# A change to a kernel

A Trainium2 kernel in Tile. Each change is traced through the code before it is run; then its result is given, and at the end why.

## The inputs

From the reference program:

~~~python
D_MODEL = 2048
BATCH = 1
SEQ = 512
DEPTH = 2
MIX_WIDTH = D_MODEL
EPS = 1e-6
BLOCK = 128
NEG = -1e30
SWA_WIDTH = MIX_WIDTH // 2
SWA_HEAD_DIM = 64
SWA_Q_HEADS = SWA_WIDTH // SWA_HEAD_DIM
SWA_KV_HEADS = 2
SWA_GROUP = SWA_Q_HEADS // SWA_KV_HEADS
WINDOW = 128
MLA_WIDTH = MIX_WIDTH - SWA_WIDTH
MLA_V_DIM = 128
MLA_HEADS = MLA_WIDTH // MLA_V_DIM
MLA_NOPE_DIM = 128
MLA_ROPE_DIM = 64
MLA_QK_DIM = MLA_NOPE_DIM + MLA_ROPE_DIM
Q_LORA_RANK = 384
KV_LORA_RANK = 256
ROPE_THETA = 10000.0
A_Q = SWA_Q_HEADS * SWA_HEAD_DIM
A_KV = SWA_KV_HEADS * SWA_HEAD_DIM
A_GATE = SWA_WIDTH
B_GATE = MLA_WIDTH
IN_WIDTH = A_Q + 2 * A_KV + A_GATE + Q_LORA_RANK + KV_LORA_RANK + MLA_ROPE_DIM + B_GATE
DEPTH_2 = 1
N_META = 16
SB_HEADS = 8
SB_HEAD_DIM = D_MODEL // 16
SB_WIDTH = SB_HEADS * SB_HEAD_DIM
POOL_WINDOWS = (2, 4, 8, 16)
POOL_GROUPS = len(POOL_WINDOWS)
POOL_WIDTH = D_MODEL // 2
POOL_GROUP_DIM = POOL_WIDTH // POOL_GROUPS
Q_BLOCK = 128
RMS_EPS = 1e-6
def setup_inputs(seed=0):
    out = dict(first_inputs(seed))
    for name, value in second_inputs(seed + 1).items():
        if name != "x":
            out[name + "_2"] = value
    return out
def setup_inputs(seed=0):
    import zlib
    import numpy as np
    out = dict(_drawn_inputs(seed))
    spreads = {}
    factors = {'attn_norm_g': 6.916,
     'swa_sinks': 3.745,
     'q_a_norm_g': 8.0,
     'kv_a_norm_g': 8.0,
     'meta_tokens_2': 4.388,
     'norm_gain_2': 5.622,
     'final_gain_2': 2.845}
    for name, (base, spread) in spreads.items():
        noise = np.random.default_rng([zlib.crc32(name.encode()), seed]).standard_normal(out[name].shape)
        drawn = base * np.exp(spread * noise) if base else spread * noise
        out[name] = __import__('jax').numpy.asarray(drawn.astype(out[name].dtype))
    for name, factor in factors.items():
        out[name] = (out[name] * factor).astype(out[name].dtype)
    return out
~~~

## The kernel

This version passes the check below. Parts that the changes do not touch are left out, as marked.

~~~python
import math
from collections import deque
from contextlib import ExitStack
import numpy as np
import concourse.bass as bass
import concourse.tile as tile
from concourse import mybir
from concourse.masks import make_identity
from concourse._compat import with_exitstack
F32 = mybir.dt.float32
F32R = mybir.dt.float32r
AF = mybir.ActivationFunctionType
ALU = mybir.AluOpType
AX = mybir.AxisListType
P = 128
S = 512
NB = S // P
DM = 2048
NC = DM // P
DEPTH = 2
EPS = 1e-6
NEG = -1e30
NM = 16
W = S + NM
HW_ = W // 2
NPAIR = 8
NHEAD = 8
SB = 8
MLA_SCALE = 192.0 ** -0.5
SB_SCALE = 128.0 ** -0.5
SLOPES = [2.0 ** (-8.0 * (h + 1) / 16.0) for h in range(16)]
POOL_W = (2, 4, 8, 16)
GRP = 3
NSLOT = 76
M2 = NM // 2
GPLAIN = 6
PRE = 4
EARLYT = 4
HEADS = {("ga", 0): 0, ("ga", 2): 1, ("ga", 4): 2, ("ga", 6): 3, ("pu", 1): 4, ("pu", 3): 5, ("pu", 5): 6, ("pu", 7): 7}
HN = S // 2
NPLAIN = 4
NSPILL = 8
SUMPAIRS = 38
NSIDE = 3
TP_WAIT = 4000
def _order1():
    seq = [("cq", 0), ("cq", 1), ("cq", 2), ("ckv", 0), ("ckv", 1), ("kr", 0)]
    for p in range(4):
        seq += [("pa", p), ("gb", 2 * p), ("pb", p), ("pc", p), ("gb", 2 * p + 1)]
    seq += [("ka", 0), ("va", 0), ("qa", 0)]
    for i in range(1, NPAIR):
        seq += [("qa", i), ("ga", i - 1)]
    return seq + [("ga", NPAIR - 1)]
def _order2():
    seq = [("gp", i) for i in range(8)]
    for g in range(4):
        seq += [("u", 2 * g), ("u", 2 * g + 1), ("k", 2 * g), ("k", 2 * g + 1), ("pw", g)]
    for kind, n in (("q", SB), ("v", SB), ("ma", NC), ("mp", NC), ("ga", SB), ("pu", NC), ("au", NC)):
        seq += [(kind, i) for i in range(n)]
    return seq
def _plain(kind, i):
    return kind == "ga" or kind == "gp" and i < GPLAIN
SEQ1 = _order1()
SEQ2 = _order2()
WCOLS = 1024
V_ATTN_G = 0
V_QA_G = V_ATTN_G + DEPTH * NC
V_KV_G = V_QA_G + DEPTH * 3
V_FIN1 = V_KV_G + DEPTH * 2
V_NORM2 = V_FIN1 + NC
V_PSC = V_NORM2 + NC
V_FIN2 = V_PSC + 8
V_SINK = V_FIN2 + NC
V_N = V_SINK + DEPTH * 16
C_COS = 0
C_SIN = C_COS + S
C_DELTA = C_SIN + S
C_DIAG = C_DELTA + 256
C_MASKB = C_DIAG + S
C_NTRI = C_MASKB + S
C_NTRIM = C_NTRI + P
C_NONE = C_NTRIM + P
C_WIN = C_NONE + P
C_ROWM = C_WIN + 240
C_N = C_ROWM + 8
@with_exitstack
def trunk_kernel(ctx, tc, xT, w_in, w_qkv, w_out, w_in2, w_pool, w_aup, w_pup, w_out2, metaT, vec, cst, outT):
    nc = tc.nc
    const = ctx.enter_context(tc.tile_pool(name="const", bufs=1))
    slots = ctx.enter_context(tc.tile_pool(name="slots", bufs=NSLOT))
    wp = ctx.enter_context(tc.tile_pool(name="wp", bufs=3))
    small = ctx.enter_context(tc.tile_pool(name="small", bufs=4))
    psum = ctx.enter_context(tc.tile_pool(name="psum", bufs=1, space=bass.MemoryType.PSUM))
    nc.scalar.preload_act_table_set("natural_log_exp_and_others")
    def slot(name, dt=F32, cols=S):
        t = slots.tile([P, W], dt, tag="s", name=name)
        return t[:, :cols]
    def ps_mm(name, cols=S):
        return psum.tile([P, S], F32, tag="mm", name=name, bufs=4)[:, :cols]
    def ps_at(name, cols=S):
        return psum.tile([P, S], F32, tag="at", name=name, bufs=4)[:, :cols]
    def f32(t):
        return t.bitcast(F32)
    def tt(out, a, b, op):
        nc.vector.tensor_tensor(out, a, b, op)
    def stt(out, a, s, b, op0, op1):
        nc.vector.scalar_tensor_tensor(out, a, s, b, op0, op1)
    def act(out, x, func, bias=0.0, scale=1.0, accum_out=None):
        if accum_out is None:
            nc.scalar.activation(out, x, func, bias=bias, scale=scale)
        else:
            nc.scalar.activation(out, x, func, bias=bias, scale=scale, accum_out=accum_out)
    def halves(t):
        return t.rearrange("p (h c) -> p h c", h=2)
    def real(t):
        return halves(t)[:, :, M2:]
    def split(src, name, cols=S, hi=None, lo=None):
        if hi is None:
            hi = slot(name + "h", F32R, cols)
            lo = slot(name + "l", F32R, cols)
        nc.scalar.copy(hi, src)
        tt(lo, src, f32(hi), ALU.subtract)
        return hi, lo
    clock = [0.0]
    def mm(out, a, b, start, stop, passes=1):
        clock[0] += passes * max(b.free_size() / 2.4, 53.0) + 3.0
        last_pe[0] = nc.tensor.matmul(out, a, b, start=start, stop=stop, skip_group_check=True).ins
    def transp(out, x):
        clock[0] += 110.0
        nc.tensor.transpose(out, x, ident)
    def mm3(out, ah, al, bh, bl, start, stop):
        mm(out, ah, bh, start, False)
        mm(out, ah, bl, False, False)
        mm(out, al, bh, False, stop)
    def mm2(out, a, bh, bl, start, stop):
        mm(out, a, bh, start, False)
        mm(out, a, bl, False, stop)
    vecs = const.tile([P, V_N], F32, name="vecs")
    nc.scalar.dma_start(vecs, vec)
    ident = const.tile([P, P], F32, name="ident")
    make_identity(nc, ident)
    ones = const.tile([P, P], F32, name="ones")
    nc.vector.memset(ones, 1.0)
    ones_r = const.tile([P, P], F32R, name="ones_r")
    nc.vector.tensor_copy(ones_r, ones)
    def vcol(i):
        return vecs[:, i:i + 1]
    wq = deque()
    wready = deque()
    def w_raw(src, n, tag="wr", bufs=3):
        raw = wp.tile([P, WCOLS], F32, tag=tag, name=tag, bufs=bufs)[:, :n]
        nc.sync.dma_start(raw, src)
        return raw
    def load_w_dma():
        src, n = wq.popleft()
        return w_raw(src, n), n
# ... lines 157 to 159 left out
    def plan_sums(pairs):
        assert len(pairs) <= SUMPAIRS
        for p in range(0, len(pairs), 2):
            ops = []
            for k in range(p, min(p + 2, len(pairs))):
                a11, a12, a21, a22 = pairs[k]
                ops += [(wsd[k, 0], a21, 0), (wsd[k, 1], a21, 0)]
            for k in range(p, min(p + 2, len(pairs))):
                a11, a12, a21, a22 = pairs[k]
                ops += [(wsd[k, 0], a22, 1), (wsd[k, 1], a11, 1)]
            presum.extend(ops)
    def behind_pe(ins):
        tc.add_manual_dep(ins.ins, last_pe[0].name, mybir.DependencyInfo(
            mybir.DependencyClass.Sync, mybir.DependencyReason.DATA), reason="pace")
    def sum_step():
        dst, src, add = presum.popleft()
        kw = {"accum_op": ALU.add} if add else {}
        behind_pe(nc.gpsimd.dma_start(dst, src, **kw))
    def pair_steps(p, a11, a12, a21, a22, n):
        st = {}
        def raw(name, src, **kw):
            st[name] = w_raw(src, n, **kw)
            return st[name]
        def plus(name):
            tt(st["s"], st["s"], st[name], ALU.add)
            return st["s"]
        make = [lambda: raw("s", wsd[p, 0], tag="ws", bufs=2), lambda: raw("a11", a11), lambda: plus("a11"),
                lambda: raw("a12", a12), lambda: raw("s3", wsd[p, 1]), lambda: plus("a12"), lambda: raw("a22", a22)]
        return [(f, n) for f in make]
    def load_w_split(raw, n):
        hi = wp.tile([P, WCOLS], F32R, tag="wh", name="wh")[:, :n]
        lo = wp.tile([P, WCOLS], F32R, tag="wl", name="wl")[:, :n]
        nc.scalar.copy(hi, raw)
        tt(lo, raw, f32(hi), ALU.subtract)
        wready.append((hi, lo))
    def next_w():
        while len(wready) < 2 and wq:
            if callable(wq[0][0]):
                make, n = wq.popleft()
                load_w_split(make(), n)
            else:
                load_w_split(*load_w_dma())
            last_pe[1] += 1
            if last_pe[1] > 12 and last_pe[1] % 4 and presum:
                sum_step()
        return wready.popleft()
    def gemm(nt, nu, nk, rhs, wide=False, cols=S):
        if wide:
            ps = [ps_mm("mmA", HW_), ps_mm("mmB", HW_)]
# ... lines 209 to 230 left out
    def start_side(g, delay=0.0):
        side.append([g, clock[0] + delay])
    def step(e):
        try:
            e[1] = clock[0] + (next(e[0]) or 0.0)
        except StopIteration:
            side.remove(e)
    def tick():
        for e in side[:NSIDE]:
            if e[1] <= clock[0]:
                step(e)
    def need(ready):
        while not ready():
            e = min(side[:NSIDE], key=lambda e: e[1])
            clock[0] = max(clock[0], e[1])
            step(e)
    def run_gemm(nu, nk, rhs, wide=False, group=1, n=S):
        g = gemm(group, nu, nk, rhs, wide, n)
        while True:
            try:
                next(g)
            except StopIteration as e:
                return e.value if wide or group > 1 else e.value[0]
            tick()
# ... lines 255 to 264 left out
        def cut(p, sl):
            return p[0][:, sl], p[1][:, sl]
        return {"t1": cut(p12, lo), "t2": cut(p12, hi), "t3": cut(p34, lo), "t4": cut(p34, hi),
                "b11": cut(a, lo), "b21": cut(b, lo), "b22": cut(b, hi)}
    def run_pair(ts, nk, skip=0):
        n = ts[0]["t1"][0].shape[1] - skip
        z, x, y = ps_mm("z", n), ps_mm("x", n), ps_mm("y", n)
        def prod(ps, key, first, last):
            wh, wl = next_w()
            for k in range(nk):
                sl = slice(k * P, (k + 1) * P)
                bh, bl = ts[k][key]
                mm3(ps, wh[:, sl], wl[:, sl], bh[:, skip:], bl[:, skip:], first and k == 0, last and k == nk - 1)
                tick()
        prod(z, "t1", True, True)
        m = slot("m15", F32, 2 * n)
        m1, m5 = m[:, :n], m[:, n:]
        nc.scalar.copy(m5, z)
        prod(x, "b11", True, True)
        nc.scalar.copy(m1, x)
        prod(y, "t2", True, True)
        ab = slot("ab", F32, 2 * n)
        a, b = ab[:, :n], ab[:, n:]
        tt(a, m1, y, ALU.subtract)
        prod(x, "b21", False, True)
        prod(y, "t3", False, True)
        tt(b, y, m1, ALU.subtract)
        prod(z, "b22", False, True)
        prod(y, "t4", False, True)
        return x, (a, z), (y, m1), (b, m5)
    def pair_out(c, sc):
        w = sc.shape[1]
        n = w // 2
        t0, t1 = slot("c0", F32, w), slot("c1", F32, w)
        tt(t0[:, :n], c[0], sc[:, :n], ALU.mult)
        tt(t1[:, n:], c[3][0], c[3][1], ALU.subtract)
        tt(t0[:, n:], c[1][0], c[1][1], ALU.add)
        tt(t0[:, n:], t0[:, n:], sc[:, n:], ALU.mult)
        tt(t1[:, :n], c[2][0], c[2][1], ALU.subtract)
        tt(t1, t1, sc, ALU.mult)
        return t0, t1
    def rsqrt_m(out, m, n):
        t = slot("rs_t", F32, n)
        act(t, m, AF.Ln)
        act(out, t, AF.Exp, scale=-0.5)
        stt(t, out, -0.5, out, ALU.mult, ALU.mult)
        tt(t, t, m, ALU.mult)
        stt(out, t, 1.5, out, ALU.add, ALU.mult)
    def rsqrt_of(out, msum, inv_d, n):
        m = slot("rs_m", F32, n)
        nc.vector.tensor_scalar(m, msum, inv_d, EPS, op0=ALU.mult, op1=ALU.add)
        rsqrt_m(out, m, n)
    def colsum(parts, n=S):
        ah, al = parts
        ps = ps_at("csum", n)
        mm2(ps, ones_r, ah, al, True, True)
        return ps
    class SumSq:
        def __init__(self, name, cols=S):
            self.acc = None
            self.name = name
            self.cols = cols
        def add(self, x, n=None):
            q = slot(self.name + "q", F32, self.cols)
            act(q, x, AF.Square)
            if self.acc is None:
                self.acc = q
            else:
                nc.gpsimd.tensor_tensor(self.acc, self.acc, q, ALU.add)
    def gate_sigmoid(g, name):
        a = slot(name + "a")
        act(a, g, AF.Abs)
        act(a, a, AF.Exp, scale=-1.0)
        act(a, a, AF.Ln, bias=1.0)
        stt(a, g, 0.0, a, ALU.min, ALU.subtract)
        act(a, a, AF.Exp)
        return a
    def gate_silu(ps, r, name, eng=nc.gpsimd):
        g = slot(name + "g")
        tt(g, ps, r, ALU.mult)
        return silu(g, name, eng)
    def silu(g, name, eng=nc.gpsimd):
        a = gate_sigmoid(g, name)
        eng.tensor_tensor(g, g, a, ALU.mult)
        return g
# ... lines 350 to 353 left out
    ident_r = const.tile([P, P], F32R, name="ident_r")
    nc.vector.tensor_copy(ident_r, ident)
    def load_consts1():
        nc.sync.dma_start(cos_t, cst[:, C_COS:C_COS + S])
        nc.sync.dma_start(sin_t, cst[:, C_SIN:C_SIN + S])
        nc.sync.dma_start(delta_t, cst[:, C_DELTA:C_DELTA + 256])
        nc.sync.dma_start(diag_t, cst[:, C_DIAG:C_DIAG + S])
    xrd = tc.dram_tile([P, NC, W], F32, name="xrd")
    xd = [tc.dram_tile([P, NC, S], F32, name=f"xd{i}") for i in range(2)]
    def split_g(x, g, name):
        hi = slot(name + "h", F32R)
        lo = slot(name + "l", F32R)
        nc.scalar.mul(hi, x, g)
        stt(lo, x, g, f32(hi), ALU.mult, ALU.subtract)
        return hi, lo
    def swa_prep(kf, vf, res):
# ... lines 370 to 380 left out
        tp = ps_at("vtp")
        for b in range(NB):
            transp(tp[:, b * P:(b + 1) * P], vf[:, b * P:(b + 1) * P])
        tv = tp.rearrange("p (b c) -> p b c", c=P)
# ... lines 385 to 392 left out
    def swa_pair(i, qps, r, st, nsink, gate, ydst):
# ... lines 394 to 403 left out
        for kv in range(2):
            nc.gpsimd.tensor_scalar(al[:, kv * 256:(kv + 1) * 256], delta_t, -SLOPES[kv * 8 + i], None, op0=ALU.mult)
        yield 4500
        while "vz" not in st:
            yield 500
        kz, vz = st["kz"], st["vz"]
        nm = small.tile([P, 8], F32, tag="nm", name="nm")
        rs = small.tile([P, 8], F32, tag="rs", name="rs")
        es = small.tile([P, 8], F32, tag="es", name="es")
        pts = []
        for b in range(NB):
            sc = ps_at("sc")
            c0 = P if b == 0 else 0
# ... lines 417 to 419 left out
            for kv in range(2):
                kh, kl = kz[kv]
                js = slice(kv * 256 + c0, kv * 256 + 256)
                mm2(sc[:, js], qs_t[kv][:, qs], kh[:, ks], kl[:, ks], True, True)
            for kv in range(2):
                js = slice(kv * 256 + c0, kv * 256 + 256)
# ... lines 426 to 430 left out
            yield 1200
        sk = nsink[:, 2 * i:2 * i + 2].unsqueeze(1).to_broadcast([P, NB, 2])
        tt(es.rearrange("p (b k) -> p b k", k=2), nm.rearrange("p (b k) -> p b k", k=2), sk, ALU.subtract)
        act(es, es, AF.Exp)
        tt(rs, rs, es, ALU.add)
        nc.vector.reciprocal(rs, rs)
        for b in range(NB):
            c0 = P if b == 0 else 0
            v = pts[b].rearrange("p (h k) -> p h k", k=256)[:, :, c0:256]
# ... lines 440 to 443 left out
        def pv(j, nq, th, tl, first):
            for kv in range(2):
                cs = slice(kv * nq * P, (kv + 1) * nq * P)
                mm2(o[kv][:, j * P:(j + nq) * P], vz[kv][:, j, :], th[:, cs], tl[:, cs], first, j == 3)
        for j in (0, 2, 1, 3):
            nq = 2 if j < 3 else 1
# ... lines 450 to 466 left out
        for kv in range(2):
# ... lines 468 to 470 left out
            tt(y[on], o[kv][on], y[on], ALU.add)
        nc.gpsimd.tensor_tensor(y, y, gate.pop(("a", i)), ALU.mult)
        ydst[8 + i] = y
    def lora_norm(pss, gcol, name, res):
# ... lines 475 to 487 left out
    def rope_of(ps, name):
        a = slot(name + "a")
        b = slot(name + "b")
        tt(a, ps, cos_t, ALU.mult)
        for q in range(4):
            src = slice(32 * q, 32 * q + 32)
            d = 32 * (q ^ 1)
            tt(b[d:d + 32], ps[src], sin_t[src], ALU.mult)
        nc.gpsimd.tensor_tensor(a, a, b, ALU.add)
        return a
    def mla_proj_a(cqn, ckvn, res):
        wh, wl = next_w()
# ... lines 500 to 511 left out
        wh, wl = next_w()
# ... lines 513 to 529 left out
        wh, wl = next_w()
# ... lines 531 to 541 left out
    def mla_head(h, pr, kr, gate, ydst):
# ... lines 543 to 547 left out
        nm = small.tile([P, 4], F32, tag="nm4", name="nm4")
        rs = small.tile([P, 4], F32, tag="rs4", name="rs4")
        pts = []
        for i in range(NB):
            n = (i + 1) * P
            sc = ps_at("msc")
            qs = slice(i * P, n)
            mm3(sc[:, :n], qh[:, qs], ql[:, qs], kh[:, :n], kl[:, :n], True, False)
            mm2(sc[:, :n], qr[:, qs], krh[:, :n], krl[:, :n], False, True)
            p = slot("mp")
            nc.vector.tensor_tensor_reduce(p[:, :n], sc[:, :n], diag_t[:, S - n:], -MLA_SCALE, 1e38, ALU.add, ALU.min,
# ... lines 559 to 567 left out
        def pv(js, offs, th, tl):
            for j in js:
                vh, vl = pr["v", j // 2]
                vs = slice((j % 2) * 256 + hh * P, (j % 2) * 256 + hh * P + P)
                cs = slice(offs[j], offs[j] + (NB - j) * P)
                mm3(o[:, j * P:], vh[:, vs], vl[:, vs], th[:, cs], tl[:, cs], j == 0, j == 2)
        for js in ((0,), (1, 3), (2,)):
# ... lines 575 to 577 left out
            for j in js:
                offs[j] = off
                for i in range(j, NB):
                    transp(tp[:, off:off + P], pts[i][:, j * P:(j + 1) * P])
                    off += P
# ... lines 583 to 595 left out
    def grouped(w, t0, n):
        for u in range(2):
            for t in range(t0, t0 + n):
                wq.append((w[t, u], WCOLS))
# ... lines 600 to 654 left out
    def load_consts2():
        for name, src, n in (("maskB", C_MASKB, S), ("tri", C_NTRI, 2 * P), ("none", C_NONE, P), ("nwin", C_WIN, 240)):
            raw = slot("craw", F32, n)
            nc.gpsimd.dma_start(raw, cst[:, src:src + n])
            k2[name] = slot(name, F32R, n)
            nc.gpsimd.tensor_copy(k2[name], raw)
        for name in ("zwh", "zwl"):
            k2[name] = slot(name, F32R, 480)
            nc.gpsimd.memset(f32(k2[name]), 0.0)
        nc.gpsimd.dma_start(rowm, cst[:, C_ROWM:C_ROWM + 8])
    rowm = small.tile([P, 8], F32, tag="rowm", name="rowm", bufs=1)
    def layer(lay, h, rd, x_src, x_dst):
        nsink = small.tile([P, 16], F32, tag="nsink", name="nsink", bufs=2)
        nc.vector.tensor_scalar(nsink, vecs[:, V_SINK + 16 * lay:V_SINK + 16 * lay + 16], -1.0, None, op0=ALU.mult)
        hget = lambda c: h[c]
        def scaled(name, ps=None):
            if ps is None:
                ps = run_gemm(2, 8, hget)
            t = slot(name)
            tt(t, ps, rd["r"], ALU.mult)
            return t
        y = [None] * NC
        ys = [None] * NC
        def yget(c):
            if ys[c] is None:
                need(lambda: y[c] is not None)
                ys[c] = split(y[c], f"y{c}")
                y[c] = None
            return ys[c]
        gate = {}
        proj = {}
        st = {}
        ckv = []
        kr = ka = None
        for kind, i in SEQ1:
            if kind == "cq":
                if i == 0:
                    pss = run_gemm(2, 8, hget, group=GRP)
                    need(lambda: "r" in rd)
                    start_side(lora_norm([scaled("cq", ps) for ps in pss], V_QA_G + 3 * lay, "cqn", st))
            elif kind == "ckv":
                ckv.append(scaled("ckv"))
                if i == 1:
                    start_side(lora_norm(ckv, V_KV_G + 2 * lay, "ckvn", st))
            elif kind == "kr":
                kr = split(rope_of(scaled("krf"), "kr"), "krs")
            elif kind == "gb":
                gate["b", i] = gate_silu(run_gemm(2, 8, hget), rd["r"], "gb")
            elif kind == "pa":
                need(lambda: "cqn" in st and "ckvn" in st)
                proj[i] = {}
                mla_proj_a(st["cqn"], st["ckvn"], proj[i])
                tick()
            elif kind == "pb":
                mla_proj_b(st["cqn"], st["ckvn"], proj[i])
                tick()
            elif kind == "pc":
                pr = proj.pop(i)
                mla_proj_c(st["ckvn"], pr)
                for hh in range(2):
                    start_side(mla_head(2 * i + hh, pr, kr, gate, y), 6000 + 3000 * hh)
            elif kind == "ka":
                ka = scaled("kaf")
            elif kind == "va":
                start_side(swa_prep(ka, scaled("vaf"), st))
            elif kind == "qa":
                yget(i)
                start_side(swa_pair(i, run_gemm(2, 8, hget), rd["r"], st, nsink, gate, y))
            elif kind == "ga":
                gate["a", i] = gate_silu(run_gemm(2, 8, hget), rd["r"], "ga")
        sq = SumSq("x")
        if lay == 1:
            sq2 = SumSq("xg")
        res = []
        for j in range(NC):
            xo = slot("xo")
            nc.sync.dma_start(xo, x_src[:, j, :])
            if j == 0:
                first = run_gemm(2, 8, yget, group=GRP)
            ps = first[j] if j < GRP else run_gemm(2, 8, yget)
            xn = slot("xn")
            tt(xn, ps, xo, ALU.add)
            nc.sync.dma_start(x_dst[:, j, :], xn)
            sq.add(xn)
            if lay == 0:
                res.append(split_g(xn, vcol(V_ATTN_G + NC * (lay + 1) + j), "h"))
            else:
                xg = slot("xg")
                nc.vector.tensor_scalar(xg, xn, vcol(V_FIN1 + j), None, op0=ALU.mult)
                sq2.add(xg)
                g2 = vcol(V_NORM2 + j)
                hi = slot("Xh", F32R, W)
                lo = slot("Xl", F32R, W)
                xr = slot("xr", F32, W)
                nc.scalar.mul(real(xr), halves(xg), g2)
                nc.scalar.mul(halves(xr)[:, :, :M2], halves(metas[:, j * NM:(j + 1) * NM]), g2)
                nc.scalar.dma_start(xrd[:, j, :], xr)
                nc.scalar.mul(real(hi), halves(xg), g2)
                stt(real(lo), halves(xg), g2, real(f32(hi)), ALU.mult, ALU.subtract)
                mt = halves(metas[:, j * NM:(j + 1) * NM])
                nc.scalar.mul(halves(hi)[:, :, :M2], mt, g2)
                stt(halves(lo)[:, :, :M2], mt, g2, halves(f32(hi))[:, :, :M2], ALU.mult, ALU.subtract)
                res.append((hi, lo))
        rn = {}
        def scales():
            parts = split(sq.acc, "cs")
            yield 6000
            r1 = slot("r", F32, S)
            if lay == 0:
                rsqrt_of(r1, colsum(parts), 1.0 / DM, S)
                rn["r"] = r1
                return
            parts2 = split(sq2.acc, "cs")
            partsm = split(metasq, "cs", NM)
            cs1 = colsum(parts)
            yield 1500
            cs2 = colsum(parts2)
            m = slot("m2")
            nc.vector.tensor_scalar(m, cs1, EPS / DM, EPS * EPS, op0=ALU.mult, op1=ALU.add)
            stt(m, cs2, 1.0 / DM, m, ALU.mult, ALU.add)
            sr = slot("sr")
            rsqrt_m(sr, m, S)
            sm = slot("sm", F32, NM)
            rsqrt_of(sm, colsum(partsm, NM), 1.0 / DM, NM)
            s = slot("sc2", F32, W)
            nc.scalar.copy(real(s), halves(sr))
            nc.scalar.copy(halves(s)[:, :, :M2], halves(sm))
            rn["s"], rn["sr"] = s, sr
            rsqrt_of(r1, cs1, 1.0 / DM, S)
            rn["r"] = r1
        start_side(scales())
        return res, rn
    squares = []
    h = []
    xs = []
    with tc.manual_schedule(engines={mybir.EngineType.Activation, mybir.EngineType.DVE, mybir.EngineType.SP}):
        def x_load(c):
            xs.append(slot("xs"))
            nc.sync.dma_start(xs[c], xT[:, c, :])
        def x_use(c):
            h.append(split_g(xs[c], vcol(V_ATTN_G + c), "h"))
            q = slot("x0q")
            act(q, xs[c], AF.Square)
            squares.append(q)
        x_load(0)
        raw0 = load_w_dma()
        for c in range(1, 8):
            x_load(c)
        raw1 = load_w_dma()
        for c in range(8, 12):
            x_load(c)
        raw2 = load_w_dma()
        for c in range(12, NC):
            x_load(c)
        load_consts1()
        x_use(0)
        load_w_split(*raw0)
        for c in range(1, 4):
            x_use(c)
        for c in range(4, 8):
            x_use(c)
        load_w_split(*raw1)
        for c in range(8, 12):
            x_use(c)
        load_w_split(*raw2)
        for c in range(12, NC):
            x_use(c)
    xs = None
    rd = {}
    def scale0():
        acc = squares[0]
        for n in range(1, NC):
            ins = nc.vector.tensor_tensor(acc, acc, squares[n], ALU.add)
            if n == 1:
                behind_pe(ins)
        squares.clear()
        parts = split(acc, "cs")
        yield 19000
        r = slot("r")
        rsqrt_of(r, colsum(parts), 1.0 / DM, S)
        rd["r"] = r
    start_side(scale0(), 12000)
    h, rd = layer(0, h, rd, xT, xd[0])
    metas = slot("metas", F32, NM * NC)
    nc.sync.dma_start(metas, metaT)
    mq = slot("mq", F32, NM * NC)
    act(mq, metas, AF.Square)
    metasq = slot("metasq", F32, NM)
    nc.vector.tensor_reduce(metasq, mq.rearrange("p (c t) -> p t c", t=NM), AX.X, ALU.add)
    X2, rd = layer(1, h, rd, xd[0], xd[1])
    h = None
    VM = slot("VM", F32, P)
    zM = slot("zM")
    RM = slot("RM")
    def softplus(z, name):
        t = slot(name, F32, z.shape[1])
        act(t, z, AF.Abs)
        act(t, t, AF.Exp, scale=-1.0)
        act(t, t, AF.Ln, bias=1.0)
        stt(t, z, 0.0, t, ALU.max, ALU.add)
        return t
    WHERE = {0: (0, 0), 1: (1, 0), 3: (1, 384), 2: (2, 0)}
    def sb_head(hd):
        raw = {}
        for kind, n in (("k", W), ("q", S), ("v", W)):
            raw[kind] = slot(kind + "r", F32, n)
            nc.scalar.dma_start(raw[kind], qkvd[kind][:, hd, :])
        yield 13000
        kh, kl = split(raw["k"], "k", W)
        qh, ql = slot("qh", F32R), slot("ql", F32R)
        nc.scalar.mul(qh, raw["q"], SB_SCALE)
        stt(ql, raw["q"], SB_SCALE, f32(qh), ALU.mult, ALU.subtract)
        vf = raw["v"]
        nc.gpsimd.tensor_copy(halves(VM[:, hd * NM:(hd + 1) * NM]), halves(vf)[:, :, :M2])
        raw = None
        yield 2000
        vh, vl = v_split(vf)
        yield 1000
        zb = [ps_at("zA"), ps_at("zB"), ps_at("zC", 256)]
        def region(j, frm=None):
            frm = j if frm is None else frm
            bk, c0 = WHERE[j]
            return bk, slice(c0 + (frm - j) * P, c0 + (NB - j) * P)
        def ks(j):
            return slice(token(j), token(j) + P)
        mm3(zb[0], kh[:, ks(0)], kl[:, ks(0)], qh, ql, True, False)
        mm(zb[0][:, :P], ident_r, maskB[:, :P], False, True)
        mm3(zb[2], kh[:, ks(2)], kl[:, ks(2)], qh[:, 256:], ql[:, 256:], True, False)
        mm(zb[2][:, :P], ident_r, maskB[:, :P], False, True)
        mm(zb[1], ident_r, maskB, True, False)
        mm3(zb[1][:, :384], kh[:, ks(1)], kl[:, ks(1)], qh[:, 128:], ql[:, 128:], False, False)
        mm3(zb[1][:, 384:], kh[:, ks(3)], kl[:, ks(3)], qh[:, 384:], ql[:, 384:], False, True)
        spf = [softplus(z, "sp") for z in zb]
        spt = [split(t, "sp", t.shape[1]) for t in spf]
        suf = {}
        below = spf[1][:, 384:]
        for j in (2, 1, 0):
            n = (NB - j) * P
            bk, sl = region(j)
            t = slot("suf", F32, n)
            nc.gpsimd.tensor_tensor(t[:, P:], spf[bk][:, sl][:, P:], below, ALU.add)
            nc.gpsimd.tensor_copy(t[:, :P], spf[bk][:, sl][:, :P])
            below = t
            suf[j] = split(t, "suf", n)
        suf[3] = tuple(t[:, 384:] for t in spt[1])
        yield 3500
        zo = (hd % 2) * 240 + 112
        nc.vector.tensor_copy(halves(zwh[:, zo:zo + NM]), halves(f32(kh))[:, :, :M2])
        nc.vector.tensor_copy(halves(zwl[:, zo:zo + NM]), halves(f32(kl))[:, :, :M2])
        win = slice(zo - NM * hd, zo - NM * hd + P)
        pm = ps_mm("zm")
        mm3(pm, zwh[:, win], zwl[:, win], qh, ql, True, True)
        if hd == 0:
            nc.scalar.copy(zM, pm)
        else:
            tt(zM, pm, zM, ALU.add)
        yield 7000
        def sp(j, frm=None):
            bk, sl = region(j, frm)
            return spt[bk][0][:, sl], spt[bk][1][:, sl]
        for j in range(NB):
            bk, sl = region(j)
            mm2(zb[bk][:, sl], tri[:, :P], *sp(j), False, True)
            if j < NB - 1:
                n = (NB - 1 - j) * P
                bk, sl = region(j, j + 1)
                mm2(zb[bk][:, sl], none, suf[j + 1][0][:, :n], suf[j + 1][1][:, :n], False, True)
        yield 1000
        pm = ps_mm("rm")
        mm2(pm, nwin[:, 112 - NM * hd:240 - NM * hd], *suf[0], True, True)
        if hd == 0:
            nc.scalar.copy(RM, pm)
        else:
            tt(RM, pm, RM, ALU.add)
        At = []
        for z in zb:
            a = slot("A", F32, z.shape[1])
            act(a, z, AF.Exp)
            At.append(split(a, "A", z.shape[1]))
        yield 7000
        o = ps_mm("so")
        for j in (0, 1, 2, 3):
            bk, sl = region(j)
            vs = slice(j * P, (j + 1) * P)
            mm3(o[:, j * P:], vh[:, vs], vl[:, vs], At[bk][0][:, sl], At[bk][1][:, sl], j == 0, j == 3)
        orw = slot("oraw")
        nc.scalar.copy(orw, o)
        nc.scalar.dma_start(od[:, hd, :], orw)
        o_raw.append(hd)
    def token(j):
        return M2 + j * P + (M2 if j >= NB // 2 else 0)
    def v_split(vf):
        tp = ps_mm("vt")
        for j in range(NB):
            transp(tp[:, j * P:(j + 1) * P], vf[:, token(j):token(j) + P])
        return split(tp, "v")
    o_raw = []
    oa = [None] * SB
    od = tc.dram_tile([P, 8, S], F32, name="od")
    opd = tc.dram_tile([P, 8, S], F32, name="opd")
    gad = tc.dram_tile([P, SB, S], F32, name="gad")
    mgd = tc.dram_tile([P, NC, S], F32, name="mgd")
    gpd = tc.dram_tile([P, 8, S], F32, name="gpd")
    ypd = tc.dram_tile([P, NC, S], F32, name="ypd")
    sgd = tc.dram_tile([P, 2 * NC, S], F32, name="sgd")
    qkvd = {k: tc.dram_tile([P, SB, n], F32, name=k + "d") for k, n in (("k", W), ("q", S), ("v", W))}
    def o_gate(hd):
        return load(od[:, hd, :], "or"), load(gad[:, hd, :], "gar")
    def meta_final():
        while len(o_raw) < SB:
            yield 500
        sp = split(softplus(zM, "spm"), "spm")
        yield 4000
        pm = ps_at("lm")
        mm2(pm, tri[:, P:], *sp, True, True)
        L = slot("Lm")
        nc.gpsimd.tensor_tensor(L, zM, RM, ALU.add)
        tt(L, pm, L, ALU.add)
        act(L, L, AF.Exp)
        Ah, Al = split(L, "Am")
        og = [o_gate(0), o_gate(1)]
        def v_rows(hd):
            mh = small.tile([P, 2 * P], F32R, tag="mh", name="mh", bufs=2)
            nc.vector.tensor_scalar(mh[:, :P], f32(vmh), rowm[:, hd:hd + 1], None, op0=ALU.mult)
            nc.vector.tensor_scalar(mh[:, P:], f32(vml), rowm[:, hd:hd + 1], None, op0=ALU.mult)
            return mh
        pv = ps_at("vmt", P)
        transp(pv, VM)
        vm = slot("vm", F32, P)
        nc.scalar.copy(vm, pv)
        vmh, vml = split(vm, "vm", P)
        mhs = [v_rows(0), v_rows(1)]
        yield 5000
        for hd in range(SB):
            mh = mhs.pop(0)
            ps = ps_at("om")
            mm3(ps, mh[:, :P], mh[:, P:], Ah, Al, True, True)
            if hd + 2 < SB:
                mhs.append(v_rows(hd + 2))
            t, g = og.pop(0)
            if hd + 2 < SB:
                og.append(o_gate(hd + 2))
            tt(t, ps, t, ALU.add)
            tt(t, t, g, ALU.mult)
            oa[hd] = split(t, f"oa{hd}")
            yield 3000
    def pool_sums(uf, w):
        cur = uf
        n = 1
        lo_c = 0
        while n < w:
            lo_c += n
            t = slot("pl", F32, W)
            nc.gpsimd.tensor_tensor(t[:, lo_c:], cur[:, lo_c:], cur[:, lo_c - n:W - n], ALU.add)
            cur = t
            n *= 2
        return cur
    def pool_diff(cur, uf, w, res, i):
        yield 9000
        d = slot("pd")
        ins = nc.vector.scalar_tensor_tensor(d, cur[:, NM:], 1.0 / w, uf[:, NM:], ALU.mult, ALU.subtract)
        behind_pe(ins)
        res[i] = split(d, "pd")
    x2 = lambda c: X2[c]
    pooled = {}
    tset = []
    op = [None] * 8
    mg = {}
    def load(src, name, n=S, queue=nc.sync):
        t = slot(name, F32, n)
        queue.dma_start(t, src)
        return t
    def t_build(get, raw, w):
        ahead = {}
        def fetch(n):
            if n < 8:
                ahead[n] = [load(raw[:, c, :], "tr", w) for c in (n, n + 8)]
        fetch(len(tset))
        yield 3000
        while len(tset) < 8:
            n = len(tset)
            fetch(n + 1)
            tset.append(t_set(get(n), get(n + 8), *ahead.pop(n)))
            yield 6500
    def u_order(t):
        u = slot("uf", F32, W)
        nc.scalar.copy(halves(u[:, NM:]), real(t))
        nc.scalar.copy(halves(u[:, :NM]), halves(t)[:, :, :M2])
        return u
    def au_loads(i):
        return load(sgd[:, i, :], "sgl"), load(ypd[:, i, :], "ypl")
    def o_load(c):
        op[c] = split(load(opd[:, c, :], "ol"), f"o{c}")
    start_side(t_build(x2, xrd, W), 6000)
    for kind, i in SEQ2:
        if (kind, i) in HEADS:
            if kind == "ga" and i == 0:
                load_consts2()
                maskB, tri, none, nwin, zwh, zwl = (k2[n] for n in ("maskB", "tri", "none", "nwin", "zwh", "zwl"))
            start_side(sb_head(HEADS[kind, i]))
            if HEADS[kind, i] == SB - 1:
                start_side(meta_final())
        if kind == "pw":
            need(lambda: 2 * i + 1 in pooled)
            wh, wl = next_w()
            rhs = [pooled.pop(2 * i), pooled.pop(2 * i + 1)]
            for d in range(2):
                gp = load(gpd[:, 2 * i + d, :], "gpl")
                ps = ps_mm("pw")
                for k in range(2):
                    sl = slice(d * 256 + k * P, d * 256 + (k + 1) * P)
                    mm3(ps, wh[:, sl], wl[:, sl], *rhs[k], k == 0, k == 1)
                t = slot("mix")
                stt(t, ps, vcol(V_PSC + 2 * i + d), gp, ALU.mult, ALU.mult)
                nc.gpsimd.dma_start(opd[:, 2 * i + d, :], t)
        elif kind == "pu":
            gp = load(sgd[:, NC + i, :], "sgl", queue=nc.scalar)
            yp = slot("yp")
            tt(yp, run_gemm(1, 8, lambda c: op[c]), gp, ALU.mult)
            nc.gpsimd.dma_start(ypd[:, i, :], yp)
        elif kind == "au":
            if i == 0:
                op = None
                need(lambda: all(t is not None for t in oa))
                tset = []
                ahead = {0: au_loads(0)}
            if i + 1 < NC:
                ahead[i + 1] = au_loads(i + 1)
            ga, yp = ahead.pop(i)
            ya = slot("ym")
            tt(ya, run_gemm(1, 8, lambda c: oa[c]), ga, ALU.mult)
            tt(ya, ya, yp, ALU.add)
            if i not in range(8, 8 + EARLYT):
                nc.scalar.dma_start(mgd[:, i, :], ya)
            mg[i] = split(ya, f"mg{i}")
            if 8 <= i < 8 + EARLYT:
                tset.append(t_set(mg[i - 8], mg[i], load(mgd[:, i - 8, :], "tr"), ya))
        elif kind == "gp" and i < GPLAIN:
            ps = run_gemm(2, 8, x2)
            need(lambda: "s" in rd)
            sp, sr = rd["s"], rd["sr"]
            nc.gpsimd.dma_start(gpd[:, i, :], gate_silu(ps, sr, "gp", nc.vector))
        elif kind == "ga":
            if i == 0:
                tset = None
            if i == SB - 1:
                for c in range(PRE):
                    o_load(c)
            nc.gpsimd.dma_start(gad[:, i, :], gate_silu(run_gemm(2, 8, x2), sr, "ga"))
            if i == SB - 1:
                X2 = None
                for c in range(PRE, 8):
                    o_load(c)
        elif i % 2 == 0:
            need(lambda: len(tset) == 8)
            w = kind in ("k", "u", "v")
            c = pair_out(run_pair(tset, 8, 0 if w else M2), sp if w else sr)
            for d, t in enumerate(c):
                if kind == "u":
                    uf = u_order(t)
                    start_side(pool_diff(pool_sums(uf, POOL_W[i // 2]), uf, POOL_W[i // 2], pooled, i + d))
                elif kind == "gp":
                    nc.gpsimd.dma_start(gpd[:, i + d, :], silu(t, "gp"))
                elif kind in qkvd:
                    nc.gpsimd.dma_start(qkvd[kind][:, i + d, :], t)
                else:
                    at = i + d + (0 if kind == "ma" else NC)
                    nc.scalar.dma_start(sgd[:, at, :], gate_sigmoid(t, "sg"))
    oa = None
    mget = lambda c: mg[c]
    acc = None
    hss = []
    def hs_load(j):
        hs = slot("hs")
        nc.sync.dma_start(hs, xd[1][:, j, :])
        stt(hs, hs, vcol(V_FIN1 + j), rd["r"], ALU.mult, ALU.mult)
        hss.append(hs)
    hsd = tc.dram_tile([P, NSPILL, S], F32, name="hsd")
    def square_gain(j, hs, n):
        q = slot("oq", F32, n)
        act(q, hs, AF.Square)
        nc.scalar.mul(hs, hs, vcol(V_FIN2 + j))
        return q
    def finish(j, ps, sl, n):
        hs = hss[j][:, sl]
        tt(hs, ps, hs, ALU.add)
        return square_gain(j, hs, n)
    def tile_done(j, q):
        if acc is not None:
            nc.gpsimd.tensor_tensor(acc, acc, q, ALU.add)
        if j < NSPILL:
            nc.gpsimd.dma_start(hsd[:, j, :], hss[j])
            hss[j] = None
        return q if acc is None else acc
# ... lines 1149 to 1178 left out
    HS = HN
    def scale_out(sl, qs):
# ... lines 1181 to 1186 left out
        for j in range(0, NC, 2):
            o = slot("out")
            for d in range(2):
                t = hss[j + d][:, sl]
                eng = nc.gpsimd if (j + d) % 3 == 1 else nc.vector
                eng.tensor_tensor(o[:, d * HS:(d + 1) * HS], t, r3, ALU.mult)
            nc.sync.dma_start(outT[:, j:j + 2, sl], o.rearrange("p (d n) -> p d n", d=2))
    for hf in range(2):
        sl = slice(hf * HS, (hf + 1) * HS)
# ... lines 1196 to 1199 left out
def _consts():
# ... lines 1201 to 1205 left out
    c[:, C_COS:C_COS + S] = np.tile(cos, (4, 1))
# ... lines 1207 to 1216 left out
    c[:, C_NTRI:C_NTRI + P] = np.where(q >= k, -1.0, 0.0)
    c[:, C_NTRIM:C_NTRIM + P] = np.where((q >= k) & (q // NM == k // NM), -1.0, 0.0)
    c[:, C_NONE:C_NONE + P] = -1.0
    c[:, C_WIN + 112:C_WIN + 128] = -1.0
    c[:, C_ROWM:C_ROWM + 8] = q // NM == np.arange(8)[None, :]
    return c
def _tiles(w, rows=None):
    K, M = w.shape
    nk = min(K // P, 8)
    a = w.reshape(K // (nk * P), nk, P, M // P, P).transpose(3, 0, 2, 1, 4)
    return a.reshape(M // P, K // (nk * P), P, nk * P)
def _cols(v):
    return np.asarray(v).reshape(-1, P).T
_PAIR = np.concatenate([np.r_[i * 64:(i + 1) * 64, (i + 8) * 64:(i + 9) * 64] for i in range(NPAIR)])
def _in_cols():
    base = dict(zip(("qa", "ka", "va", "ga", "cq", "ckv", "kr", "gb"), np.cumsum([0, 1024, 128, 128, 1024, 384, 256, 64])))
    cols = []
    for kind, i in SEQ1:
        if kind in ("qa", "ga"):
            cols.append(base[kind] + _PAIR[i * P:(i + 1) * P])
        elif kind == "kr":
            cols.append(base[kind] + np.arange(P) % 64)
        elif kind in base:
            cols.append(base[kind] + i * P + np.arange(P))
    return np.concatenate(cols)
def _in2_cols():
    base = dict(zip(("q", "k", "v", "ga", "u", "gp", "ma", "mp"),
                    np.cumsum([0, 1024, 1024, 1024, 1024, 1024, 1024, 2048])))
    return np.concatenate([base[kind] + i * P + np.arange(P) for kind, i in SEQ2 if kind in base])
def _qkv_pack(wq, wkv):
    def kc(w):
        return w.reshape(-1, P, w.shape[1]).transpose(1, 0, 2).reshape(P, -1)
    out = []
    for p in range(4):
        h0, h1 = 2 * p, 2 * p + 1
        qn = [kc(wq[:, h * 192:h * 192 + 128]) for h in (h0, h1)]
        kn = [kc(wkv[:, h * 256:h * 256 + 128]) for h in (h0, h1)]
        qr = kc(np.concatenate([wq[:, h * 192 + 128:(h + 1) * 192] for h in (h0, h1)], 1))
        v = kc(np.concatenate([wkv[:, h * 256 + 128:(h + 1) * 256] for h in (h0, h1)], 1))
        out.append(np.concatenate([qn[0], qn[1], kn[0], qr, kn[1], v], 1))
    return np.stack(out)
def kernel(**inputs):
# ... lines 1259 to 1264 left out
    host = {
# ... lines 1266 to 1273 left out
        "w_out2": _tiles(a["w_out_2"][0]),
        "metaT": a["meta_tokens_2"].T.reshape(NC, P, NM).transpose(1, 0, 2).reshape(P, NC * NM),
        "vec": np.concatenate([_cols(a["attn_norm_g"]), _cols(a["q_a_norm_g"]), _cols(a["kv_a_norm_g"]),
                               _cols(a["final_norm_g"]), _cols(a["norm_gain_2"]), _cols(a["pool_scale_2"]),
                               _cols(a["final_gain_2"]), np.broadcast_to(sinks, (P, sinks.size))], 1),
        "cst": _consts(),
    }
    nc = bacc.Bacc("TRN2", target_bir_lowering=False, num_devices=1)
    arrays, args = {}, []
    for name, v in host.items():
        v = np.ascontiguousarray(v)
        arrays[f"in_{name}"] = v
        args.append(nc.dram_tensor(f"in_{name}", v.shape, F32, kind="ExternalInput").ap())
    out = nc.dram_tensor("out_0", (P, NC, S), F32, kind="ExternalOutput").ap()
# ... lines 1288 to 1293 left out
~~~

## The check

Each version is built for the chip and then run in the instruction-level simulator with its race detector on. The run must end, and the outputs must be finite and agree with the reference within bounds. A version can fail by a data race, a semaphore race, a deadlock, NaN or inf, wrong values, a read of memory that it has not written, or a refusal by the build. The simulator fills memory that was never written with NaN and refuses most reads of bytes that still belong to an earlier tile. Tile gives a tile its slot at its first write; tiles of one tag take their slots in the order in which the code first writes them, while other ready work may be reordered; a deadlock over slots is found when the kernel is built.

## Change 1, to the kernel above

~~~diff
--- before.py
+++ after.py
@@ -859,7 +859,7 @@
         for kind, n in (("k", W), ("q", S), ("v", W)):
             raw[kind] = slot(kind + "r", F32, n)
             nc.scalar.dma_start(raw[kind], qkvd[kind][:, hd, :])
-        yield 13000
+        yield 15000
         kh, kl = split(raw["k"], "k", W)
         qh, ql = slot("qh", F32R), slot("ql", F32R)
         nc.scalar.mul(qh, raw["q"], SB_SCALE)
@@ -886,18 +886,7 @@
         mm3(zb[1][:, 384:], kh[:, ks(3)], kl[:, ks(3)], qh[:, 384:], ql[:, 384:], False, True)
         spf = [softplus(z, "sp") for z in zb]
         spt = [split(t, "sp", t.shape[1]) for t in spf]
-        suf = {}
-        below = spf[1][:, 384:]
-        for j in (2, 1, 0):
-            n = (NB - j) * P
-            bk, sl = region(j)
-            t = slot("suf", F32, n)
-            nc.gpsimd.tensor_tensor(t[:, P:], spf[bk][:, sl][:, P:], below, ALU.add)
-            nc.gpsimd.tensor_copy(t[:, :P], spf[bk][:, sl][:, :P])
-            below = t
-            suf[j] = split(t, "suf", n)
-        suf[3] = tuple(t[:, 384:] for t in spt[1])
-        yield 3500
+        yield 5000
         zo = (hd % 2) * 240 + 112
         nc.vector.tensor_copy(halves(zwh[:, zo:zo + NM]), halves(f32(kh))[:, :, :M2])
         nc.vector.tensor_copy(halves(zwl[:, zo:zo + NM]), halves(f32(kl))[:, :, :M2])
@@ -915,13 +904,13 @@
         for j in range(NB):
             bk, sl = region(j)
             mm2(zb[bk][:, sl], tri[:, :P], *sp(j), False, True)
-            if j < NB - 1:
-                n = (NB - 1 - j) * P
-                bk, sl = region(j, j + 1)
-                mm2(zb[bk][:, sl], none, suf[j + 1][0][:, :n], suf[j + 1][1][:, :n], False, True)
+            for k in range(j + 1, NB):
+                bk, sl = region(j, k)
+                mm2(zb[bk][:, sl], none, *sp(k), False, True)
         yield 1000
         pm = ps_mm("rm")
-        mm2(pm, nwin[:, 112 - NM * hd:240 - NM * hd], *suf[0], True, True)
+        for k in range(NB):
+            mm2(pm[:, k * P:], nwin[:, 112 - NM * hd:240 - NM * hd], *sp(k), k == 0, k == NB - 1)
         if hd == 0:
             nc.scalar.copy(RM, pm)
         else:
~~~

### Trace

1. Hunks in order.
   - (a) `yield 13000` becomes `yield 15000` after the three `qkvd` loads. Only the build-time clock is touched.
   - (b) The `suf` block goes: three "s" tiles `t`, three pairs of splits, six GpSimd instructions, and `suf[3]`. `yield 3500` becomes `yield 5000`.
   - (c) The `none` product into `zb[bk]` uses `sp(k)` for every k above j, instead of one `suf[j + 1]` product. PSUM tag "at".
   - (d) The "rm" product becomes four `mm2` calls on narrowing columns of one "mm" tile.

2. Names. Does any remaining line use `suf`, `below` or the old `n`? In the printed `sb_head`, `suf` was read only in the `none` product and in `*suf[0]`, and both are replaced. `sp` is defined after `yield 7000`, ahead of both new uses. It reads `spt[bk][0][:, sl]` and `spt[bk][1][:, sl]`, which `spt = [split(t, "sp", t.shape[1]) for t in spf]` writes in full. No name is missing.

3. The layout, with `WHERE = {0: (0, 0), 1: (1, 0), 3: (1, 384), 2: (2, 0)}`.
   - region(0) is bank tile 0, 0:512.
   - region(1) is tile 1, 0:384.
   - region(2) is tile 2, 0:256.
   - region(3) is tile 1, 384:512.

   The tiles of `zb` and `spt` are 512, 512 and 256 wide, so every slice is inside its tile.

4. The new inner loop by hand, output width against operand width.
   - j=0: k=1 writes tile 0, 128:512 (384) with sp(1) of 384. k=2 writes 256:512 (256) with sp(2) of 256. k=3 writes 384:512 (128) with sp(3) of 128.
   - j=1: k=2 writes tile 1, 128:384 (256). k=3 writes 256:384 (128).
   - j=2: k=3 writes tile 2, 128:256 (128).
   - j=3: the range is empty.

   Every pair of widths agrees. The inner `bk, sl` overwrites the outer pair only after the `tri` product has used it, and `sp` has its own locals.

5. Is the sum the same? The old `suf[2]` held sp(2) on query 2 and sp(2)+sp(3) on query 3. `suf[1]` put sp(1) on query 1 and added `below` on queries 2 and 3. So for key block j and query block q the old product summed sp(k) for k from j+1 to q. In the new loop query 3 of j=0 receives k=1, 2, 3; query 2 receives k=1, 2; query 1 receives k=1. The terms are identical. Each is a high and low half through `mm2`, accumulated in fp32, so precision does not drop.

6. Flags on `zb`. `mm2(..., False, True)` has start False throughout. The Trainium skill's PSUM page says a matmul without `first_mm` accumulates where the bit is set, and that `last_mm` has no observable effect. Which bits are set? Tile 0 was started by `mm3(zb[0], ..., True, False)` over 512 columns, tile 1 by `mm(zb[1], ident_r, maskB, True, False)` over 512, tile 2 by an `mm3` over its 256. All target columns therefore add. Repeated stop flags change nothing.

7. The "rm" product. k=0: `pm[:, 0:]`, 512 columns, sp(0) of 512, start True on the high half only. k=1: `pm[:, 128:]`, 384 columns. k=2: 256. k=3: `pm[:, 384:]`, 128, stop True. Only the very first matmul clears bits and it sets all 512 columns, so the later ones add. Query q gets sp(0) to sp(q), which is the old `suf[0]`. The stationary slice `112 - NM * hd:240 - NM * hd` is unchanged: 112:240 for hd=0, 0:128 for hd=7, inside 240. The copy or add into `RM` reads a fully written tile.

8. Operands and engines. The new moving operands are F32R SBUF tiles from `split`, against the F32R `none` and `nwin`. `mm2` on `tri` already pairs the same dtypes. The minimum width is 128 and the maximum 512, within one bank. The removed GpSimd work touched only SBUF and no explicit wait belonged to it.

9. Hazards on the same bytes. Softplus reads `zb` in PSUM before PE adds to it again; the final `act(a, z, AF.Exp)` reads after. These are Tile-tracked accesses with generated waits. PE matmuls complete in program order, as the TensorE page states, so the extra accumulating writes land in issue order before the Exp that depends on them. No raw semaphore is introduced.

10. Could longer yields deadlock the slots? The danger is two heads holding `zb` at once: three tiles each against `bufs=4`. The second head's softplus tiles would come before the first head's `slot("A")` in the "s" order, while its `zb` waited for the first head's Exp. The window from `zb` to Exp was 3500+7000+1000 = 11500 and is now 13000.

    The closest starts are ("pu", 1), 3, 5, 7: two one-chunk gemms, each 8·3 matmuls of about 216, or 10.4 µs in all. That alone is less than 13 µs, so the question stays open until head work is counted.

11. The clock also advances for the heads' own matmuls, counted in columns.
    - `zb` about 4480, `zm` 1536, `so` 3840.
    - `tri` 2560.
    - `none` now 2·1280 = 2560 (was 1536).
    - `rm` now 2·1280 = 2560 (was 1024).

    That is about 17500 columns, 7.3 µs, plus 0.4 µs of transposes. With heads in steady flow a start-to-start spacing of about 18 µs results, against about 17 before, so the spacing exceeds the 13 µs window by some 5 µs. In the `ga` part two two-chunk gemms give over 20 µs. The last heads have eight more `pu` gemms to finish in, before the `need` at ("au", 0). Left-out lines of `gemm` fix the tick points, so this is an estimate.

12. Does NSIDE=3 stall anything? The yields of a head total 38000 against three spacings of about 54000, so about two to three heads run together. `meta_final` enters last and spins on `while len(o_raw) < SB`, giving its step back each time.

13. "s" slots. Each head drops nine requests: three `t` and six halves. `spt` lives until "rm" instead of the `tri`/`none` loop, one yield of 1000 longer, and `raw` 2000 longer. Six `spt` tiles were already live beside up to six `suf` halves, so the peak falls rather than rises.

14. Weighing. The sums, widths and flags agree in every trip. The riskiest new access is the "rm" accumulation on narrowing columns, closed by `k == 0` starting all 512 columns. What remains is a slot deadlock from shifted interleaving, judged unlikely given fewer slots and the spacing above. The forecast is that the version will pass.

Verdict before the run: it passes the check (chance of passing: 85 in 100).

### Result

The version deadlocked.

~~~text
DeadlockException: Deadlock detected!
Tile ws_24408 (needed by I-24409, InstDMACopy from kernel.py::152) is waiting for a slot of tag 'ws' (without tag= or offset=, a tile's tag is its name) of pool 'wp' (bufs=2); all of that tag's slots are held by ws_23939, ws_24168.
Tile wh_22215 (needed by I-22217, InstTensorCopy from kernel.py::192) is waiting for a slot of tag 'wh' (without tag= or offset=, a tile's tag is its name) of pool 'wp' (bufs=3); all of that tag's slots are held by wh_21843, wh_21903, wh_22048.
Tile zC_21912 (needed by I-21917, InstMatmult from kernel.py::127) is waiting for a slot of tag 'at' of pool 'psum' (bufs=4); all of that tag's slots are held by zA_21768, zA_21910, zB_21769, zC_21770.
Tile wr_22471 (needed by I-22472, InstDMACopy from kernel.py::152) is waiting for a slot of tag 'wr' (without tag= or offset=, a tile's tag is its name) of pool 'wp' (bufs=3); all of that tag's slots are held by wr_22213, wr_22313, wr_22367.
If the tiles on a line above must be live at the same time, raise bufs= for their tag or give some of them another tag.
  line 1277, in kernel: with tile.TileContext(nc) as tc, tc.manual_schedule(engines={mybir.EngineType.PE}):
~~~

## Trying a fix

On the "at" line, zC_21912 belongs to a later head whose zA_21910 took the fourth slot; the other three hold zA_21768, zB_21769 and zC_21770 of the head before. PE follows code order, so the earlier head's `tri`, `none` and Exp cannot come first. Window from `zb` to Exp: 3500+7000+1000 = 11500 before, 13000 with `yield 5000`, which set the fault off. Step 11 used steady flow. Likely at ("pu", 1) to ("pu", 3), the older head has little but its `so` product left: 10.4 µs of gemms plus 1.6 µs is 12, between both windows. With nothing left over, the spacing is 10.4. A repair must bring the window below 10.4. Cutting `yield 7000` to 2500 gives 8500 and keeps the change's new yields. The wr, wh and ws waits follow from this stall.

~~~diff
--- before.py
+++ after.py
@@ -898,5 +898,5 @@
         else:
             tt(zM, pm, zM, ALU.add)
-        yield 7000
+        yield 2500
         def sp(j, frm=None):
             bk, sl = region(j, frm)
~~~

The window becomes 5000+2500+1000 = 8500, about 1.9 µs below the two gemms alone, which should absorb late ticks. The next head's `zb` then follows the earlier Exp in code order, so its three tiles find slots. A head's yields total 33500 against 34500 originally, and the `suf` slots are gone, so the "s" peak should not grow. What remains is a hidden order shift or coarse ticks in left-out lines of `gemm`; both look unlikely. Chance of passing: 84 in 100.

The patched version passed the check.

The run confirms that the shorter window lets the build finish and the outputs hold; the patched version was not run on a chip. It does not prove where the heads met: the spacings of 12 and 10.4 rest on left-out lines of `gemm`. "A repair must bring the window below 10.4" is false: the original passed with yields of 11500. The windows in the try are sums of yields, and that is too low. The step with `tri` and `none` clocks 20 matmuls, about 2.2 µs, against its `yield 1000` (14 matmuls, about 1.7 µs, before the change). The windows are thus at least 12.2 µs before, 14.2 with the change and 9.7 with the patch. So 12 does not lie "between both windows", and the margin below 10.4 is at most 0.7 µs, not "about 1.9 µs". That `yield 5000` alone set the fault off was not tested either. "`tri`, `none` and Exp cannot come first" is certain only for the Exp. The patch cures this order by pacing; `bufs=4` still cannot hold the tiles of two heads.

## Why change 1 failed

A PSUM slot of tag `at` is free only after its last reader, here `act(a, z, AF.Exp)`. With PE under `manual_schedule`, matmuls keep the written order. If `tri` and `none` are left, they wait behind the second head's blocked matmul. If only the last step is left, its `slot("A")` tiles come after the second head's softplus tiles in the order of tag "s". Either way no slot is freed.

Before the change the yields from `zb` to the Exp, 11500, kept the heads apart in this order. Nothing else did: two heads need six tiles and `bufs=4` holds four. The patched version's 8500 keeps them apart again by pacing.

On a chip. The build stops while the instructions are being ordered, so no program exists and nothing reaches a chip.

The trace in hindsight. Step 10 named the right fault and left the question open. Its 13000 is the sum of the yields, not the whole window, which is at least 14.2 µs. Step 11 closed it with an average: "With heads in steady flow a start-to-start spacing of about 18 µs results". The comparison has to hold for the closest pair of starts, and the matmuls of other heads widen a spacing only if they fall between those two starts. At the first starts of the `pu` part, after the wider spacing of the `ga` part, likely little of that work does.

The head's own matmuls lengthen the window only where a step clocks more than its yield. In `e[1] = clock[0] + (next(e[0]) or 0.0)` Python reads `clock[0]` before `next` runs the step, so that work passes inside the delay. The `zb` and `zm` steps fit inside theirs. The `tri` and `none` step does not: its 2.2 µs exceed `yield 1000` by about 1.2 µs. A late `tick` adds more.

Step 11 set its spacing against "the 13 µs window" and left out that excess. It also gave `zb` "about 4480" columns; the two mask products, the `maskB` product and the `mm3` calls sum to 4608. Step 13's relief concerned tag "s", whose slots the message does not name.

To carry over. When a change alters yields or matmul counts in paced side work that holds PSUM slots, compare the hold with the closest spacing of two starts, not with the steady average, especially where PE order is fixed. Check in the stepping code whether the work's own clocked matmuls fall inside a yield or add to it.
